# A change to a kernel

A Trainium2 kernel in Tile. Each change is traced through the code before it is run; then its result is given, and at the end why.

## The inputs

From the reference program:

~~~python
D_MODEL = 1024
BATCH = 1
SEQ = 256
DEPTH = 2
GRID_W = 64
CTX_LEN = 256
N_MIXERS = 2
CHUNK = 64
EPS = 1e-6
N_ADA = 6
M_HEADS = 4
M_DV = D_MODEL // M_HEADS
M_DK = M_DV // 2
M_CONV = 3
M_QK = M_HEADS * M_DK
M_V = M_HEADS * M_DV
M_PROJ = 2 * M_QK + 2 * M_V + 4 * M_HEADS
H_HEADS = 8
H_DK = 128
H_DV = D_MODEL // H_HEADS
H_K = H_HEADS * H_DK
H_V = H_HEADS * H_DV
H_PROJ = 3 * H_K + 2 * H_V
N_EXPERTS = 16
N_GROUPS = 4
E_PER_GROUP = N_EXPERTS // N_GROUPS
TOP_K = 2
D_EXPERT = 512
N_MLSTM = (DEPTH + 1) // 2
N_HGRN = DEPTH // 2
kernel_name = 'hybrid_mlstm_hgrn2_moe_dit'
_drawn_inputs = setup_inputs
def setup_inputs(seed: int = 0) -> dict:
    key = jax.random.key(seed)
    ks = iter(jax.random.split(key, 32))
    f32 = jnp.float32
    def w(shape, fan_in, scale=1.0):
        return (scale * fan_in ** -0.5) * jax.random.normal(next(ks), shape, f32)
    def gain(shape):
        return 1.0 + 0.05 * jax.random.normal(next(ks), shape, f32)
    def small(shape, s=0.02):
        return s * jax.random.normal(next(ks), shape, f32)
    forget_base = jnp.linspace(3.0, 6.0, M_HEADS, dtype=f32)
    zeros_h = jnp.zeros((M_HEADS,), f32)
    gate_base = jnp.concatenate([zeros_h, forget_base, zeros_h, forget_base])
    return {
        'x': jax.random.normal(next(ks), (BATCH, SEQ, D_MODEL), f32),
        'c': jax.random.normal(next(ks), (BATCH, D_MODEL), f32),
        'ctx': jax.random.normal(next(ks), (BATCH, CTX_LEN, D_MODEL), f32),
        'c_ctx': jax.random.normal(next(ks), (D_MODEL,), f32),
        'ada_w': w((DEPTH, D_MODEL, N_ADA * D_MODEL), D_MODEL, 0.5),
        'ada_b': small((DEPTH, N_ADA * D_MODEL)),
        'norm_mix_g': gain((DEPTH, D_MODEL)),
        'norm_ffn_g': gain((DEPTH, D_MODEL)),
        'final_g': gain((D_MODEL,)),
        'm_w_in': w((N_MLSTM, D_MODEL, M_PROJ), D_MODEL),
        'm_conv_w': w((N_MLSTM, M_CONV, 2 * M_QK), M_CONV),
        'm_conv_b': small((N_MLSTM, 2 * M_QK)),
        'm_gate_b': gate_base + small((N_MLSTM, 4 * M_HEADS), 0.1),
        'm_head_g': gain((N_MLSTM, M_V)),
        'm_w_out': w((N_MLSTM, M_V, D_MODEL), M_V),
        'h_w_in': w((N_HGRN, D_MODEL, H_PROJ), D_MODEL),
        'h_lower_bounds': small((DEPTH, 2 * H_K), 0.1),
        'h_head_g': gain((N_HGRN, H_V)),
        'h_w_out': w((N_HGRN, H_V, D_MODEL), H_V),
        'router_w': w((D_MODEL, N_EXPERTS), D_MODEL),
        'router_bias': small((N_EXPERTS,), 0.01),
        'e_w_gate': w((DEPTH, N_EXPERTS, D_MODEL, D_EXPERT), D_MODEL),
        'e_w_up': w((DEPTH, N_EXPERTS, D_MODEL, D_EXPERT), D_MODEL),
        'e_w_down': w((DEPTH, N_EXPERTS, D_EXPERT, D_MODEL), D_EXPERT),
    }
def setup_inputs(seed=0):
    import zlib
    import numpy as np
    out = dict(_drawn_inputs(seed))
    spreads = {}
    factors = {'m_conv_b': 8.0, 'm_head_g': 3.044, 'h_lower_bounds': 8.0, 'h_head_g': 2.81}
    for name, (base, spread) in spreads.items():
        noise = np.random.default_rng([zlib.crc32(name.encode()), seed]).standard_normal(out[name].shape)
        drawn = base * np.exp(spread * noise) if base else spread * noise
        out[name] = __import__('jax').numpy.asarray(drawn.astype(out[name].dtype))
    for name, factor in factors.items():
        out[name] = (out[name] * factor).astype(out[name].dtype)
    return out
~~~

## The kernel

This version passes the check below. Parts that the changes do not touch are left out, as marked.

~~~python
import math
from contextlib import ExitStack
import concourse.bass as bass
import concourse.tile as tile
from concourse import mybir
from concourse.masks import make_identity
import concourse._compat as _compat
def _warn_once_fixed(msg, *args, **kwargs):
    kwargs.pop("level", None)
_compat.warn_once_per_call_stack = _warn_once_fixed
_compat.log.warn_once_per_call_stack = _warn_once_fixed
FT = mybir.dt.float32
# ... lines 13 to 23 left out
NE = 16
# ... lines 25 to 29 left out
class Net:
# ... lines 31 to 52 left out
    def psum(self, tag, shape=(128, 512)):
        return self.ps.tile(list(shape), FT, name=tag, tag=tag, bufs={"mm": 4, "s": 2, "bc": 2}[tag])
# ... lines 55 to 144 left out
    def vectors(self, i):
        nc, R = self.nc, self.R[i]
        n = (4, 12)[i]
        p = self.psum("bc", [128, KT, n])
# ... lines 149 to 268 left out
    def normT(self, l, S, cols=False, dg=None):
# ... lines 270 to 286 left out
        def first(i, k2, f):
            G, sh = self.G1[l], self.modc[l][:, 0]
            p = self.psum("bc")
# ... lines 290 to 321 left out
    def tok_proj(self, xT, js, ps):
        js = list(js)
        ps += [self.psum("mm") for _ in range((len(js) + 1) // 2)]
        for kk in range(0, KT, 4):
            u = self.unit()
            for i, j in enumerate(js):
                for k in range(4):
                    self.mm3(ps[i // 2][:, (i % 2) * 256:(i % 2) * 256 + 256],
                             [x[:, kk + k, j * 128:(j + 1) * 128] for x in xT], [x[:, k] for x in u],
# ... lines 331 to 366 left out
    def gates(self, p):
# ... lines 368 to 371 left out
        F = F[0:36]
# ... lines 373 to 399 left out
    def m_conv(self, h, a, p):
# ... lines 401 to 403 left out
        xs = self.wk.tile([128, 2, 256], FT, name="cx", tag="t2")
# ... lines 405 to 443 left out
    def m_core(self, h, q, k, V, H):
        nc, mp = self.nc, self.mp
        nm, Wt, pos = [], [], ({}, {})
        for d in range(2):
            b = self.psum("bc", [128, 512])
# ... lines 449 to 454 left out
            Wt.append(mp.tile([128, 10, 128], FT, name=f"W{d}", tag=f"W{d}"))
        for s in range(4):
# ... lines 457 to 460 left out
            for d in range(2):
                W = Wt[d]
# ... lines 463 to 466 left out
                for r0, r1 in self.runs([t for t in ts if t != s]):
                    nc.scalar.activation(W[:, at[r0]:at[r0] + r1 - r0],
                                         nm[d][0][:, r0 * 128:r1 * 128].rearrange("p (a b) -> p a b", b=128),
                                         AF.Exp, bias=a)
                nc.scalar.activation(W[:, at[s]], nm[d][1][:, s], AF.Exp, bias=a)
                for r0, r1 in self.runs(ts):
                    x = W[:, at[r0]:at[r0] + r1 - r0]
# ... lines 474 to 493 left out
    def gate(self, H, hT, js, heads, u):
# ... lines 495 to 502 left out
        for p in ps:
            gs.append(self.wk.tile([128, 512], FT, name="og", tag="t2"))
# ... lines 505 to 512 left out
    def gates_silu(self, H, hT):
# ... lines 514 to 517 left out
        for u in range(4):
# ... lines 519 to 523 left out
            g = self.wk.tile([128, 2, 2, 128], FT, name="og", tag="t2")
# ... lines 525 to 534 left out
    def readout(self, H, nj, gcol, out, cols=False):
# ... lines 536 to 539 left out
        for k in range(KT):
            if k == KT // 2:
                yield
            p = self.psum("bc", [128, 512])
# ... lines 544 to 578 left out
    def router_T(self, S, u):
# ... lines 580 to 582 left out
        for k in range(2):
            p = self.psum("bc")
# ... lines 585 to 594 left out
    def hgrn_consts(self):
# ... lines 596 to 616 left out
        sx, tx = [self.wk.tile([128, 512], I32, name=n, tag="t2")[:, 0:128] for n in ("sx", "tx")]
# ... lines 618 to 630 left out
    def h_proj(self, h, hT, out):
# ... lines 632 to 638 left out
        for a in range(3):
# ... lines 640 to 653 left out
            s = self.wk.tile([128, 512], FT, name="sgm", tag="t2")
# ... lines 655 to 661 left out
            P = f[:, 256:512]
# ... lines 663 to 671 left out
    def h_core(self, h, pr, I, O):
# ... lines 673 to 705 left out
        p = self.psum("bc")
# ... lines 707 to 716 left out
        p = self.psum("bc")
# ... lines 718 to 746 left out
        p = self.psum("bc", [128, 2, 128])
# ... lines 748 to 753 left out
        for j in range(2):
            p = self.psum("bc", [128, 2, 128])[:, 0]
# ... lines 756 to 762 left out
    def moe_consts(self, router_w, router_bias):
# ... lines 764 to 769 left out
        it = self.wk.tile([128, 512], I32, name="it", tag="t2")
# ... lines 771 to 804 left out
    def route(self, l, S, side, rows):
# ... lines 806 to 825 left out
        if not self.chip:
            self.H2 = self.dr.tile([T, D], FT, name=f"H2_{l}")
        hs = self.hs
        def modulated(j):
# ... lines 830 to 834 left out
            if not self.chip:
# ... lines 836 to 839 left out
        bc = lambda a: a[:, None, :].to_broadcast([128, J, NE])
        sel = wk.tile([128, J, NE], FT, name="sel", bufs=1)
        v.tensor_tensor(sel, s, bc(self.rb), op=OP.add)
# ... lines 843 to 896 left out
        with nc.allow_low_precision(reason="whole numbers below 2^13"):
            v.tensor_reduce(qi, x, axis=AX.X, op=OP.add)
        self.pos = mo.tile([128, 2, J], FT, name="pos", bufs=1)
        v.tensor_copy(self.pos, qi)
        x0 = self.pickM(0, 0, self.pickP(0, 0))
        v.tensor_scalar(qs, qi, 63, None, op0=OP.bitwise_and)
        sf = wk.tile([128, 2, J], FT, name="qsf", bufs=1)
        cf = wk.tile([128, 2, J], FT, name="qcf", bufs=1)
        v.tensor_copy(sf, qs)
        v.scalar_tensor_tensor(cf, qs, -1.0, qi, op0=OP.mult, op1=OP.add)
        hp = self.h2p
        self.x0 = self.xpose(x0, 0)
        for j in range(J):
            nc.tensor.matmul(p[:, 64:64 + NE], self.ones, M[:, j], start=j == 0, stop=j == J - 1)
        A = hp.tile([128, 2, J, 128], FT, name="A")
        B = hp.tile([128, 2, J, 128], FT, name="B")
        kj = [(k, j) for k in range(2) for j in range(J)]
        p2 = self.psum("s", [128, 3, 128])
        for k, j in kj:
            v.tensor_scalar(A[:, k, j], self.iotaS, sf[:, k, j:j + 1], None, op0=OP.is_equal)
            v.tensor_scalar(B[:, k, j], self.iotaC, cf[:, k, j:j + 1], pb[:, k, j:j + 1], op0=OP.is_equal, op1=OP.mult)
        yield
        for k, j in kj:
            nc.tensor.matmul(p2[:, 0], A[:, k, j], B[:, k, j], start=(k, j) == kj[0], stop=(k, j) == kj[-1])
        ix = mo.tile([128, 2, NE * 8], I32, name="slotix", bufs=1)
        f0 = hp.tile([128, 128], FT, name="f0")
        f1 = hp.tile([128, 128], FT, name="f1")
        v.tensor_scalar(f0, p2[:, 0], float(T - 4096), -2.0 * T, op0=OP.is_ge, op1=OP.mult)
        v.tensor_scalar(f1, p2[:, 0], 2.0, self.half8, op0=OP.mult, op1=OP.add)
        v.tensor_tensor(ix[:, 0], f0, f1, op=OP.add)
        v.tensor_copy(ix[:, 1], f1)
        self.ix = ix.bitcast(U32)
        NB = T // 64
        fl = wk.tile([1, NB, NE], FT, name="flf", bufs=1)
        self.fl = mo.tile([1, NB, NE], I32, name="fl", bufs=1)
        self.lv = mo.tile([1, NE], I32, name="lv", bufs=1)
        self.anym = mo.tile([1, 1], I32, name="anym", bufs=1)
        v.tensor_tensor(fl, p[0:1, None, 64:64 + NE].to_broadcast([1, NB, NE]), self.blk[:, :NB], op=OP.is_gt)
        v.tensor_tensor(self.lv, fl[:, 1], fl[:, 2], op=OP.add)
        with nc.allow_low_precision(reason="zero or one"):
            v.tensor_reduce(self.anym, fl[:, self.NP], axis=AX.X, op=OP.max)
        v.tensor_copy(self.fl, fl)
        fh = wk.tile([1, NB, NE], FT, name="fhf", bufs=1)
        self.fh = mo.tile([1, NB, NE], I32, name="fh", bufs=1)
        v.tensor_scalar(fh, self.blk[:, :NB], 32.0, None, op0=OP.add)
        v.tensor_tensor(self.fh, p[0:1, None, 64:64 + NE].to_broadcast([1, NB, NE]), fh, op=OP.is_gt)
        self.late = mo.tile([1, 1], I32, name="late", bufs=1)
        v.tensor_tensor(self.late, self.fl[:, 1, NE - 1:], self.anym, op=OP.max)
        self.tk = mo.tile([128, NE * 8], FT, name="tk", bufs=1)
        v.tensor_scalar(self.tk, ix[:, 0], self.half, None, op0=OP.subtract)
        if self.chip:
            self.tkp = mo.tile([128, 2, NE // 2], FT, name="tkp", bufs=1)
            first = self.tk.rearrange("p (i s b) -> p s i b", s=2, b=8)[:, :, :, 0]
            for h in range(2):
                for o in range(2):
                    r = slice(64 * o, 64 * o + 64)
                    nc.gpsimd.tensor_copy(self.tkp[r, h], first[r, h ^ o])
        self.sw = mo.tile([128, 2, 128], FT, name="sw", bufs=1)
        self.scat = []
        if not self.chip:
            self.moves(self.gather, 0)
            for e in range(1, self.AHEAD):
                self.gather(e, 0)
            for e in range(1, self.MORE):
                self.moves(self.gather, e)
        for i in sorted(set(side)):
            for k, j in kj:
                if side[j] == i:
                    v.tensor_scalar(B[:, k, j], self.iotaC, cf[:, k, j:j + 1], w[:, k, j:j + 1], op0=OP.is_equal,
                                    op1=OP.mult)
        yield
        for i in sorted(set(side)):
            sj = [(k, j) for k, j in kj if side[j] == i]
            for k, j in sj:
                nc.tensor.matmul(p2[:, 1 + i], A[:, k, j], B[:, k, j], start=(k, j) == sj[0], stop=(k, j) == sj[-1])
            nc.scalar.activation(self.sw[:, i], p2[:, 1 + i], AF.Copy)
    NP, AHEAD, MORE = 3, 3, 2
    def moe_tiles(self, late=False):
        nc = self.nc
        if late:
# ... lines 977 to 983 stand in the diff
            for x in sum(self.yt, []):
                nc.gpsimd.memset(x, 0.0)
            return
        tiles = lambda name, n: [self.mo.tile([128, 512], FT, name=f"{name}{i}", bufs=1) for i in range(n)]
        if self.chip:
            self.xg = [tiles("xa", 2), *[tiles("xb", 1)] * 2]
            self.tokens(self.mo.tile([128, self.T], I32, name="it2", bufs=1))
            return
        self.xg = [tiles("xa", self.AHEAD + 1), tiles("xb", self.MORE + 1), tiles("xc", self.MORE + 1)]
        for x in sum(self.xg, []):
            nc.gpsimd.memset(x, 0.0)
    def tokens(self, t):
        self.it2 = t
        self.nc.gpsimd.iota(t, pattern=[[2, self.T]], base=0, channel_multiplier=0)
    def xtile(self, e, b):
        return self.xg[b][e % len(self.xg[b])]
    def ytile(self, e, b):
        return self.yt[b][e % len(self.yt[b])]
    def gather(self, e, b, x=None):
        nc = self.nc
        a = e * 8 + b
        nc.gpsimd.indirect_dma_start(
            out=self.xtile(e, b) if x is None else x, out_offset=None,
            in_=self.H2.rearrange("t (h c) -> (t h) c", h=2),
            in_offset=bass.IndirectOffsetOnAxis(ap=self.ix[:, 0, a:a + 1], axis=0),
            bounds_check=2 * self.T - 1, oob_is_err=False)
    def scatter(self, e, b):
        c = e * 8 + b
        self.nc.gpsimd.memset(self.spacer, 0.0)
        i = self.nc.gpsimd.indirect_dma_start(
            out=self.F[self.l].rearrange("t (h c) -> (t h) c", h=2),
            out_offset=bass.IndirectOffsetOnAxis(ap=self.ix[:, 1, c:c + 1], axis=0),
            in_=self.ytile(e, b), in_offset=None,
            bounds_check=4 * self.T - 1, oob_is_err=False)
        for x in self.scat:
            self.tc.declare_no_dep(i.ins, x.ins, reason="rows of other tokens or choices")
        self.scat.append(i)
    def pickP(self, e, b):
        v, J = self.nc.vector, self.T // 128
        t = self.pos
        if e or b:
            t = self.wk.tile([128, 2, J], FT, name="pt")
            v.tensor_scalar(t, self.pos, -512.0 * e - 64.0 * b, None, op0=OP.add)
        E = self.wk.tile([128, 512], FT, name="pe", tag="t3" if b else "ab")[:, 0:J * 128].rearrange(
            "p (k s) -> p k s", s=64)
        v.tensor_tensor(E, self.iotaS[:, None, 0:64].to_broadcast([128, 2 * J, 64]),
                        t.rearrange("p k j -> p (k j)")[:, :, None].to_broadcast([128, 2 * J, 64]), op=OP.is_equal)
        P = E[:, 0:J]
        v.tensor_tensor(P, P, E[:, J:], op=OP.add)
        return P
    def pickM(self, e, b, P):
        p = self.psum("s" if b else "bc")
        J = self.T // 128
        for j in range(J):
            for h in range(2):
                self.nc.tensor.matmul(p[64 * h:64 * h + 64], P[:, j], self.hs[j][:, h * 512:(h + 1) * 512], start=j == 0,
                                      stop=j == J - 1)
        x = self.xtile(e, b)
        self.nc.scalar.activation(x, p, AF.Copy)
        return x
    def xpose(self, x, b, xT=None):
        nc = self.nc
        p = self.psum("s" if b else "bc")
        for q in range(4):
            nc.tensor.transpose(p[:, q * 128:(q + 1) * 128], x[:, q * 128:(q + 1) * 128], self.ident)
        if xT is None:
            xT = self.xT(b)
        nc.scalar.activation(xT.rearrange("p a b -> p (a b)"), p, AF.Copy)
        return xT
    def xT(self, b):
        return (self.ml if b else self.mo).tile([128, 4, 128], FT, name=f"xT{b}", bufs=1 if b else 2)
    def gate_up(self, W, xT, arm=0, few=False, mid=None):
        nc = self.nc
        p = self.psum("s" if arm else "mm")
        g = 32 if few else 64
        n = 8 * g
        for k in range(KT):
            if mid and k == KT // 2:
                next(mid)
            x = xT[:, k % 4, (k // 4) * 64:(k // 4) * 64 + g]
# ... lines 1064 to 1070 stand in the diff
        return a
    def downT(self, a, arm=0):
        nc = self.nc
        pt = self.psum("s" if arm else "bc")
        n = a.shape[1] // 128
        for f in range(n):
            nc.tensor.transpose(pt[:, f * 64:(f + 1) * 64], a[:, f * 128:(f + 1) * 128], self.ident[:64, :64])
        aT = (self.ml.tile([128, 256], FT, name=f"aT{arm}") if arm else
              self.wk.tile([128, 512], FT, name="aT", tag="t2"))[:, 0:64 * n].rearrange("p (a b) -> p a b", a=n)
        nc.scalar.activation(aT, pt[:, 0:64 * n].rearrange("p (a b) -> p a b", a=n), AF.Copy)
        return aT
    def downM(self, W, aT, arm=False, swap=False, mid=None):
        p = self.psum("s" if arm else "mm")
        few = aT.shape[1] == 2
        g = 32 if few else 64
        n, m = 8 * g, 128 // g
        for f in range(4):
            if mid and f == 2:
                mid()
            x = aT[:, f % 2, f // 2 * 32:f // 2 * 32 + 32] if few else aT[:, f]
            for i in range(m):
                o = (i + swap * m // 2) % m * n
                self.nc.tensor.matmul(p[g * i:g * i + g, 0:n], x, W[2][:, f, o:o + n], start=f == 0, stop=f == 3)
        return p
    def weigh(self, p, e, b, y=None, few=False):
        v = self.nc.vector
        c = e * 8 + b
        swap = self.swap(e, b)
        if y is None:
            ys = [self.yp[e // 2 % 2][h ^ swap] for h in range(2)] if self.chip and b == 0 else [self.ytile(e, b)] * 2
        else:
            ys = [y] * 2
        if few:
            part = [(slice(64 * h, 64 * h + 32), slice(256 * q, 256 * q + 256),
                     slice(64 * h + 32 * q, 64 * h + 32 * q + 32)) for h in range(2) for q in range(2)]
        else:
            rs = (slice(0, 128),) if ys[0] is ys[1] else (slice(0, 64), slice(64, 128))
            part = [(r, slice(0, 512), r) for r in rs]
        z = self.wk.tile([128, 512], FT, name="ze", tag="t3") if 0 in self.g2 else None
        g = self.g2x if swap else self.g2[1]
        for r, x, o in part:
            q, y = p[o, 0:x.stop - x.start], ys[r.start // 64]
            v.scalar_tensor_tensor(y[r, x], q, self.sw[r, 1, c:c + 1], g[r, x], op0=OP.mult, op1=OP.mult)
            if 0 in self.g2:
                v.scalar_tensor_tensor(z[r, x], q, self.sw[r, 0, c:c + 1], self.g2[0][r, x], op0=OP.mult, op1=OP.mult)
        if 0 in self.g2:
            for h in range(0, 128, 64) if few else (0,):
                r = slice(h, h + 32) if few else slice(0, 128)
                v.tensor_tensor(y[r], y[r], z[r], op=OP.add)
    def swap(self, e, b):
        return bool(self.chip and b == 0 and e % 2)
    def arms(self, f, n, engines):
        nc = self.nc
        eng = dict(g=(ET.Pool, nc.gpsimd), p=(ET.PE, nc.tensor), a=(ET.Activation, nc.scalar), v=(ET.DVE, nc.vector))
        return self.tc.Switch({eng[x][0]: eng[x][1].value_load(f, min_val=0, max_val=n - 1) for x in engines}, n)
    def moves(self, move, e, engines="g"):
        for arm in self.arms(self.lv[:, e:e + 1], 3, engines):
            for b in range(1, 1 + arm):
                move(e, b)
    def choice(self, e, b):
        c = e * 8 + b
        if self.chip:
            P = self.wk.tile([128, 512], FT, name="cb", tag="t3")[:, 0:self.T]
        else:
            P = self.xtile(e + 1, b)[:, 0:self.T] if b < self.NP else self.xg[1][2][:, 0:self.T]
        self.nc.vector.tensor_scalar(P, self.it2, self.tk[:, c:c + 1], None, op0=OP.is_equal)
        return P
    def choices(self, i):
        Ps = [self.ml.tile([128, self.T], FT, name=f"c{h}") for h in range(2)]
        for h in range(2):
            self.nc.vector.tensor_scalar(Ps[h], self.it2, self.tkp[:, h, i:i + 1], None, op0=OP.is_equal)
        return Ps
    def combine(self, e, b, y=None, P=None, before=None, after=None):
        nc = self.nc
        two = type(P) is list
        if not two:
            y = self.ytile(e, b) if y is None else y
            P = self.choice(e, b) if P is None else P
        for j, s in enumerate(self.S):
            if before:
                before(j)
            for h in range(2):
                p = self.psum("s" if b else "mm")
                t = slice(j * 128, (j + 1) * 128)
                if two:
                    nc.tensor.matmul(p, P[h][:, t], self.yp[e // 2 % 2][h], start=True, stop=True)
                else:
                    o = slice(64 * h, 64 * h + 64)
                    nc.tensor.matmul(p, P[o, t], y[o], start=True, stop=True)
                x = s[:, h * 512:(h + 1) * 512]
                nc.vector.tensor_tensor(x, x, p, op=OP.add)
            if after:
                after(j)
    def more(self, W, e, b):
        if b >= self.T // 64:
            return
        for arm in self.arms(self.fl[:, b, e:e + 1], 2, "gpav"):
            if arm == 1:
                if W is None:
                    W = []
                    for i, w in enumerate(self.ew):
                        n = w.shape[2]
                        t = self.slot(("x", "x", "z" if self.chip else "y")[i]).rearrange("p (k n) -> p k n", n=n)
                        self.nc.gpsimd.dma_start(t, w[e].rearrange("(k p) f -> p k f", p=128))
                        W.append(t)
                x, y = self.xg[2][0], self.yt[2][0]
                if self.chip:
                    x = self.pickM(2, 2, self.pickP(e, b))
                else:
                    self.gather(e, b, x)
                a = self.gate_up(W, self.xpose(x, 1), 1)
# ... lines 1182 to 1204 stand in the diff
            self.combine(e, b)
    def fetch(self, e):
        if e + self.AHEAD < NE:
            self.gather(e + self.AHEAD, 0)
        if e + self.MORE < NE:
            self.moves(self.gather, e + self.MORE)
    def experts(self, l, route):
        nc, chip = self.nc, self.chip
        nxt = self.x0
        for e in range(NE):
            xT, last = nxt, e == NE - 1
            W = [self.take(("e", l, e, i)) for i in range(3)]
            P = C = None
            if chip:
                if not last:
                    P = self.pickP(e + 1, 0)
                if e and e % 2 == 0:
                    C = self.choices(e // 2 - 1)
            else:
                if e:
                    self.fetch(e)
                if last:
                    self.limit = None
                    self.tokens(self.xg[0][1].bitcast(I32)[:, 0:self.T])
            nxt = None if last else self.xT(0)
            def run(few):
                a = self.gate_up(W, xT, few=few, mid=None if e else route)
                if e == 0:
                    next(route, None)
                    yield
                if not last:
                    x = self.pickM(e + 1, 0, P) if chip else self.xtile(e + 1, 0)
                if C:
# ... lines 1238 to 1250 stand in the diff
                    self.fetch(e)
            else:
                for many in self.arms(self.fh[:, 0, e:e + 1], 2, "pav"):
                    for _ in run(not many):
                        pass
            if not last:
                if not chip:
                    self.scatter(e, 0)
                    self.moves(self.scatter, e)
                self.done(3)
    def moe_chunks(self, l, wg, wu, wd):
        r = lambda w: w.rearrange("(k p) f -> p k f", p=128)
        for i in range(3 * NE):
            e, m = divmod(i, 3)
            w = (wg, wu, wd)[m][l, e]
            n = w.shape[1]
            self.add(("e", l, e, m), [(slice(0, n), r(w))], (4096 // n, n), ("ppppxxy", "ppppxxzz")[l][i % (7 + l)])
        if l in self.F:
            T = self.F[l].shape[0] // 2
            for c in range(T // 256):
                self.add(("F", l, c), [(slice((2 * j + k) * D, (2 * j + k + 1) * D),
                                        self.F[l][k * T + (2 * c + j) * 128:k * T + (2 * c + j + 1) * 128][:, None, :])
                                       for j in range(2) for k in range(2)], (1, 4096))
    def zero_rows(self, l):
        z = self.wk.tile([128, 512], FT, name="z", tag="t3")
        self.nc.gpsimd.memset(z, 0.0)
        o = self.F[l].rearrange("(p r) (h c) -> p (r h) c", p=128, c=512)
        self.nc.scalar.dma_start(o, z[:, None, :].to_broadcast(list(o.shape)))
    def moe_layer(self, l, S, side, pools, ew):
        nc = self.nc
        J = len(S)
        chip = self.chip = l not in self.F
        self.T = J * 128
        self.ew = [w[l] for w in ew]
        with ExitStack() as ph:
            self.mo = ph.enter_context(self.pool(f"mo{l}", 2))
            self.wx["x"] = ph.enter_context(self.pool(f"wx{l}", SLOTS["x"]))
            if chip:
                self.wx["z"] = ph.enter_context(self.pool(f"wz{l}", SLOTS["z"]))
            self.l, self.S = l, S
            with self.pool(f"h2{l}", 1, "right") as self.h2p:
                rows, self.g2 = {}, {}
                for i in sorted(set(side)):
                    rows[3, i] = self.row(l, i, 3, self.h2p.tile([128, D], FT, name=f"r3{i}"), nc.sync)
                    t = self.g2[i] = self.mo.tile([128, 512], FT, name=f"g2{i}", bufs=1)
                    for h in range(2):
                        nc.sync.dma_start(t[64 * h:64 * h + 64], self.MD[l][i, 5 * D + h * 512:5 * D + (h + 1) * 512]
                                          .partition_broadcast(64))
                if not chip:
                    self.limit = next(i for i, e in enumerate(self.plan) if e[0] == ("F", l, 0))
                if chip:
                    self.g2x = self.mo.tile([128, 512], FT, name="g2x", bufs=1)
                    for h in range(2):
                        nc.gpsimd.tensor_copy(self.g2x[64 * h:64 * h + 64], self.g2[1][64 - 64 * h:128 - 64 * h])
                self.pump()
                self.moe_tiles()
                route = self.route(l, S, side, rows)
                next(route)
                experts = self.experts(l, route)
                next(experts)
            if not chip:
                pools.close()
            self.ml = ph.enter_context(self.pool(f"ml{l}", 1))
            if not chip:
                self.wx["y"] = ph.enter_context(self.pool(f"wy{l}", SLOTS["y"], "right"))
            self.moe_tiles(late=True)
            for _ in experts:
                pass
            self.done(3)
            fs = None
            if not chip:
                fs = [self.take(("F", l, c))[:, 0].rearrange("p (j k d) -> p j k d", j=2, k=2) for c in range(J // 2)]
                fs = [f[:, j] for f in fs for j in range(2)]
            P = self.choices(NE // 2 - 1) if chip else self.choice(NE - 1, 0)
            for arm in self.arms(self.anym if chip else self.late, 2, "gpav"):
                if arm == 1:
                    if not chip:
                        self.moves(self.combine, NE - 1, "pv")
                    for arm in self.arms(self.anym, 2, "gpav"):
                        if arm == 1:
                            for e in range(NE):
                                self.more(None, e, self.NP)
            if chip:
# ... lines 1334 to 1337 left out
            dg = None if chip else self.wk.tile([128, J, 128], FT, name="dg", tag="t3")
            def after(j):
                if j > 1 or j == 1 and chip:
                    i = 2 * len(rs)
                    r = self.rstd(S[i:i + 2], D, [self.xg[not chip][1].bitcast(mybir.dt.bfloat16)] * 2)
                    for k in range(0 if chip else 2):
# ... lines 1344 to 1349 left out
            self.combine(NE - 1, 0, P=P, before=None if chip else before, after=after)
            if chip:
# ... lines 1352 to 1542 left out
            I = n.hp.tile([128, 4, D], FT, name="I", tag="H")
# ... lines 1544 to 1617 left out
~~~

## The check

Each version is built for the chip and then run in the instruction-level simulator with its race detector on. The run must end, and the outputs must be finite and agree with the reference within bounds. A version can fail by a data race, a semaphore race, a deadlock, NaN or inf, wrong values, a read of memory that it has not written, or a refusal by the build. The simulator fills memory that was never written with NaN and refuses most reads of bytes that still belong to an earlier tile. Tile gives a tile its slot at its first write; tiles of one tag take their slots in the order in which the code first writes them, while other ready work may be reordered; a deadlock over slots is found when the kernel is built.

## Change 1, to the kernel above

~~~diff
--- before.py
+++ after.py
@@ -977,7 +977,7 @@
             if self.chip:
                 v = [self.spare[:, i, h * 512:(h + 1) * 512] for i in range(2) for h in range(2)]
                 self.yp = v[:2], v[2:]
-                self.yt = [v] + [[self.ml.tile([128, 512], FT, name=f"y{i}")] for i in "bc"]
+                self.yt = [v] + [[self.ml.tile([128, 512], FT, name="yb")]] * 2
             else:
                 tiles = lambda name, n: [self.ml.tile([128, 512], FT, name=f"{name}{i}") for i in range(n)]
                 self.yt = [tiles("ya", 3), tiles("yb", 2), tiles("yc", 1)]
@@ -1064,7 +1064,7 @@
             for i in range(0, 128, g):
                 nc.tensor.matmul(p[i:i + g, 0:n], x, W[i // 64][:, k, i * 8 % 512:i * 8 % 512 + n],
                                  start=k == 0, stop=k == KT - 1)
-        a = (self.ml.tile([64, 512], FT, name="sg") if arm else
+        a = (self.ml.tile([64, 512], FT, name=f"sg{arm}") if arm else
              self.wk.tile([128, 512], FT, name="sg", tag="ab")[0:64])[:, 0:n]
         nc.scalar.activation(a, p[0:64, 0:n], AF.Silu)
         nc.vector.tensor_tensor(a, a, p[64:128, 0:n], op=OP.mult)
@@ -1182,23 +1182,29 @@
                 self.weigh(self.downM(W, self.downT(a, 1), True), e, b, y)
                 self.combine(e, b, y)
                 self.more(W, e, b + 1)
-    def blocks(self, W, e, b, t):
+    def blocks(self, W, e, b, a):
         if b + 1 == self.NP:
-            self.finish(W, e, b, t)
+            self.finish(W, e, b, self.downT(a, b))
             return
         for arm in self.arms(self.fl[:, b + 1, e:e + 1], 2, "pav"):
             if arm == 0:
-                self.finish(W, e, b, t)
+                self.finish(W, e, b, self.downT(a, b))
             else:
-                x = self.pickM(e, b + 1, self.pickP(e, b + 1)) if self.chip else self.xtile(e, b + 1)
                 xT = self.xT(b + 1)
-                self.finish(W, e, b, t, mid=lambda: self.xpose(x, b + 1, xT))
+                if self.chip:
+                    x = self.pickM(e, b + 1, self.pickP(e, b + 1))
+                    self.finish(W, e, b, self.downT(a, b), mid=lambda: self.xpose(x, b + 1, xT))
+                else:
+                    self.xpose(self.xtile(e, b + 1), b + 1, xT)
+                    t = self.downT(a, b)
                 for many in self.arms(self.fh[:, b + 1, e:e + 1], 2, "pav"):
-                    t2 = self.downT(self.gate_up(W, xT, b + 1, not many), b + 1)
+                    a2 = self.gate_up(W, xT, b + 1, not many)
+                    if not self.chip:
+                        self.finish(W, e, b, t)
                     if many:
-                        self.blocks(W, e, b + 1, t2)
+                        self.blocks(W, e, b + 1, a2)
                     else:
-                        self.finish(W, e, b + 1, t2, True)
+                        self.finish(W, e, b + 1, self.downT(a2, b + 1), True)
     def finish(self, W, e, b, t, few=False, mid=None):
         self.weigh(self.downM(W, t, b > 0, self.swap(e, b), mid), e, b, few=few)
         if self.chip and b:
@@ -1238,13 +1244,12 @@
                     self.combine(e - 2, 0, P=C)
                 if not chip and not last:
                     self.xpose(x, 0, nxt)
-                t = self.downT(a)
                 if chip and not last:
                     self.xpose(x, 0, nxt)
                 if few:
-                    self.finish(W, e, 0, t, True)
+                    self.finish(W, e, 0, self.downT(a), True)
                 else:
-                    self.blocks(W, e, 0, t)
+                    self.blocks(W, e, 0, a)
             if e == 0:
                 yield from run(False)
                 if not chip:
~~~

### Trace

1. Hunks in order.
 - `moe_tiles`, chip branch: `self.yt = [v] + [[... name="yb"]] * 2`. Blocks 1 and 2 of the chip layer share one [128, 512] tile in `ml`; `yc` goes away there.
 - `gate_up`: the arm tile `sg` becomes `sg1` or `sg2`, [64, 512] in `ml`.
 - `blocks`: takes `a` (gate·up product) in place of its transpose `t`. `downT` moves inside the arms. The non-chip path transposes the next block first, then runs `gate_up` of block b+1 before `finish` of block b, inside the `fh` switch. Among the tags touched: `ab`, `t2`, `aT1`, `aT2`, `xT1`, `xT2`, and PSUM `bc`, `mm`, `s`.
 - `run`: `t = self.downT(a)` removed; `downT` is called in the few branch or inside `blocks`.

2. Shared `yb`: who writes and reads it? For the chip layer `ytile(e, 1)` is `self.yt[1][e % 1]` and `ytile(e, 2)` is `self.yt[2][e % 1]`, both the same object. `sum(self.yt, [])` lists it twice, so `memset` on gpsimd runs twice over the same partitions, which is harmless. Trip with three blocks: `finish(1)` does `weigh` into `yb`, then the `if self.chip and b:` branch is followed by `self.combine(e, b)`, whose `tensor.matmul(p, P[o, t], y[o])` reads it. `finish(2)` comes later in code in each path, so its write is a WAR dependency on one tile, tracked by Tile. `scatter`, a deferred reader of a ytile, runs only under `if not chip`.

3. Does the few form leave foreign rows in `yb`? With few, `part` writes rows 0:32 and 64:96 across both 256-column halves. Rows 32:64 and 96:128 keep older values, now possibly block 1's. `fh` is count > 64b + 32, so those slots are empty when few is taken, and `choice` compares `it2` with `tk`, which for an empty slot (p2 = 0, at least T − 4096) is shifted by −2T and equals no token. P is 0 there, and the stale contents are finite after the memset. The product adds 0, as it did for stale rows of earlier experts.

4. `more` on chip: `x, y = self.xg[2][0], self.yt[2][0]` now takes `yb`. `weigh(..., y)` is not few and writes all 128 rows, then `combine(e, b, y)` reads. It runs after every expert. No earlier reader is overtaken.

5. `a` across the switch at block 0. `a` sits in `wk` tag `ab`, first written by the Silu `activation` in `gate_up`. Its readers are now `downT(a, 0)` in both arms of `arms(self.fl[:, 1, e:e + 1], 2, "pav")`, so its release falls after the switch. Does anything inside want an `ab` slot? `pickP(e, 1)` uses `tag="t3" if b`, and b is 1. `gate_up` with arm 1 or 2 uses `ml`. `choice` on chip uses `t3`, `ze` uses `t3`, and `aT` uses `t2`. None takes `ab`. The other live `ab` tile, P of expert e+1, is held across `gate_up` in the passing code too, since `pickM(e + 1, 0, P)` follows it; the peak in `ab` stays at two. The next expert's `pickP` comes after both are released.

6. `sg1` across the inner switch. With b = 0 and many, a2 is `sg1` and goes into `blocks(W, e, 1, a2)`. Readers: `downT(a, 1)` in arm 0 and in arm 1. Arm 1 then calls `gate_up(W, xT, 2, ...)`, which writes `sg2`. Had the tag been one, this would wait for a slot whose readers span the enclosing switch; with two tags no wait arises. At b = 2, `b + 1 == self.NP` ends recursion with `downT(a, 2)`, so no `sg3` appears. `more` uses arm 1 with its own sequential `sg1` tiles.

7. Non-chip `t` across the `fh` switch. b = 0: `t` is in `wk` `t2`, read by `finish(W, e, 0, t)` in both arms; inside, `downT(a2, 1)` uses `aT1` in `ml`. b = 1: `t` is `aT1`, live into the switch; inside, `downT(a2, 2)` takes `aT2`. `xT1` is live there while `xT2` is created. No tag is requested while its own single slot is held.

8. PSUM, non-chip, deepest path: `xpose` block 1 in `s`, `downT` in `bc`, `gate_up(1)` in `s`, `finish(0)` in `mm`, `xpose` block 2 in `s`, `downT(a, 1)` in `s`, `gate_up(2)` in `s`, `finish(1)` in `s`, `downT(a, 2)` in `s`, `finish(2)` in `s`. Each is evacuated before the second following use, with two buffers. Chip: `xpose(x, 0, nxt)` takes `bc`, then `downT` takes `bc`; the swapped order has no dependence between the two. On chip, `mid` still writes `xT` before `gate_up` reads it in program order.

9. Is every block finished exactly once? Non-chip, two blocks, few second: arm 1, `gate_up(1)`, `finish(0, t)`, then `finish(1, downT(a2, 1), True)`. Many second: `finish(0)`, then `blocks(1)` arm 0 gives `finish(1)`. Three blocks: 0, 1, 2 once each. The chip `finish(b)` stands before the inner loop and is guarded inside by `if not self.chip`. All precede `self.scatter(e, 0)`.

10. Shapes: few gives g = 32, n = 256, so `a` is [64, 256]; `downT` makes two 64-column groups, `aT.shape[1] == 2`, matching `few=True`. Full gives four groups. `a` passed to `blocks` is always the full form.

11. Engines inside `"pav"` switches: `finish`, `xpose`, `downT`, `weigh` and `combine` issue on tensor, scalar and vector only. No gpsimd or DMA instruction enters. Matmul outputs go to PSUM, and GpSimd, which per the Trainium skill's PSUM page cannot touch PSUM, is not given any.

12. Expert 0: `a` lives over the `yield` while `h2p` and `pools` close, but it belongs to `wk`, and it crossed that yield before as well. `W` crosses that yield too, as before.

13. Space in `ml`: chip loses `yc` (2048 B) and gains `sg2` (2048 B, since a tile reserves its bytes on all partitions), net 0. Non-chip gains 2048 B. The pool sizes and `SLOTS` are left out, so no total can be formed; growth is small.

14. Weighing. No missing write, lost order or slot cycle turned up. The riskiest new access is the product of block 1 held over nested switches while block 2 is computed, closed by `name=f"sg{arm}"`; next is the shared `yb`, closed by the `combine` directly after each chip `weigh`. What remains is 2 KiB more in the layer-0 pool. The forecast is that the version builds and agrees with the reference.

Verdict before the run: it passes the check (chance of passing: 82 in 100).

### Result

The version passed the check.

## Why change 1 passed

A near version deadlocked:

~~~text
DeadlockException: Deadlock detected!
Tile sg_3976 (needed by I-3942, BassTileSwitchBlock from kernel.py::1200) is waiting for a slot of tag 'sg' (without tag= or offset=, a tile's tag is its name) of pool 'ml0' (bufs=1); all of that tag's slots are held by sg_3837.
If the tiles on a line above must be live at the same time, raise bufs= for their tag or give some of them another tag.
  line 1619, in kernel: with tile.TileContext(nc) as tc:
~~~

From that version to this one:

~~~diff
--- before.py
+++ after.py
@@ -978,5 +978,5 @@
                 v = [self.spare[:, i, h * 512:(h + 1) * 512] for i in range(2) for h in range(2)]
                 self.yp = v[:2], v[2:]
-                self.yt = [v] + [[self.ml.tile([128, 512], FT, name=f"y{i}")] for i in "bc"]
+                self.yt = [v] + [[self.ml.tile([128, 512], FT, name="yb")]] * 2
             else:
                 tiles = lambda name, n: [self.ml.tile([128, 512], FT, name=f"{name}{i}") for i in range(n)]
@@ -1065,5 +1065,5 @@
                 nc.tensor.matmul(p[i:i + g, 0:n], x, W[i // 64][:, k, i * 8 % 512:i * 8 % 512 + n],
                                  start=k == 0, stop=k == KT - 1)
-        a = (self.ml.tile([64, 512], FT, name="sg") if arm else
+        a = (self.ml.tile([64, 512], FT, name=f"sg{arm}") if arm else
              self.wk.tile([128, 512], FT, name="sg", tag="ab")[0:64])[:, 0:n]
         nc.scalar.activation(a, p[0:64, 0:n], AF.Silu)
~~~

The easiest break is the life of block 1's gate·up product. `blocks` now receives `a`, and both arms of its `fl` switch read it through `self.downT(a, b)`. At b = 1, arm 1 of that switch calls `gate_up(W, xT, b + 1, ...)` and asks for block 2's product. A switch is scheduled as one unit, so the outer slot is freed only after it, although arm 1 of layer 0 reads `a` before that call.

`ml` is opened with one buffer, and a tile without a tag is keyed by its name. `name=f"sg{arm}"` therefore gives `sg1` and `sg2` separate slots. Recursion stops at `b + 1 == self.NP`, so no third arm product is requested.

The near version had `name="sg"`. Its message says that `sg_3976`, needed by a `BassTileSwitchBlock`, waits for tag `sg` of pool `ml0` (bufs=1), held by `sg_3837`. It also places that switch block at line 1200, which by the first diff's line numbers is the `fh` switch in `blocks`. At b = 0 the outer product lies in `wk`, not in `ml`, so the code makes those two the products of blocks 2 and 1; the message does not name the blocks. The slot rule comes from the code and the message.

The merge of `yb` and `yc` also holds: each chip `weigh` into `yb` is followed by its `combine` before the next write in code. The near deadlock was found while building, so nothing reached a chip.

The trace in hindsight. The forecast was right. Step 6 decided it: it predicted that one shared tag would wait for a slot whose readers span the enclosing switch, which is the near version's message. Recounted: `sg2` adds 512 × 4 = 2048 B; the chip layer drops one 2048 B tile, net 0, and layer 0 gains 2048 B.

Step 13 could form no total; the pass settles that the added tile fits. Step 5 rested on the unprinted buffer count of `ab` and step 7 on that of `t2`; the pass settles that no slot cycle arises there. Step 3 took the meaning of `fh` from `self.blk`, whose fill is left out; the pass fits that reading.

To carry over. When a change moves a tile's reader into the arms of a Tile switch, check whether anything inside that switch, recursion included, first writes another tile of the same name in a pool with one buffer, even where the arm reads the outer tile first.
